# A change to a kernel

A Trainium2 kernel in raw Bass. Each change is traced through the code before it is run; then its result is given, and at the end why.

## The inputs

From the reference program:

~~~python
D_MODEL = 1024
BATCH = 1
SEQ = 256
DEPTH = 2
N_EVEN = (DEPTH + 1) // 2
N_ODD = DEPTH // 2
EPS = 1e-6
ATTN_WIDTH = D_MODEL // 2
CONV_WIDTH = D_MODEL // 2
DA_HEADS = 4
DA_HEAD_DIM = ATTN_WIDTH // (2 * DA_HEADS)
DA_V_DIM = 2 * DA_HEAD_DIM
Q_BLOCK = 128
CONV_KERNEL = 31
CONV_GROUPS = 8
AB_IN_WIDTH = 3 * ATTN_WIDTH + 2 * CONV_WIDTH
HGRN_HEADS = 8
HGRN_KDIM = D_MODEL // HGRN_HEADS
HGRN_VDIM = D_MODEL // HGRN_HEADS
HGRN_CHUNK = 32
HGRN_IN_WIDTH = 4 * D_MODEL
FFN_DENSE = 2816
N_EXPERTS = 8
TOP_K = 2
FFN_EXPERT = 3584
kernel_name = 'hybrid_diffattn_conformer_hgrn2_moe'
_drawn_inputs = setup_inputs
def setup_inputs(seed: int = 0) -> dict:
    key = jax.random.key(seed)
    ks = jax.random.split(key, 22)
    def normal(k, shape, scale):
        return jax.random.normal(k, shape, jnp.float32) * scale
    def gain(k, shape):
        return 1.0 + normal(k, shape, 0.02)
    return {
        'x': normal(ks[0], (BATCH, SEQ, D_MODEL), 1.0),
        'mix_norm': gain(ks[1], (DEPTH, D_MODEL)),
        'ffn_norm': gain(ks[2], (DEPTH, D_MODEL)),
        'ab_w_in': normal(ks[3], (N_EVEN, D_MODEL, AB_IN_WIDTH), D_MODEL ** -0.5),
        'ab_w_out': normal(ks[4], (N_EVEN, ATTN_WIDTH + CONV_WIDTH, D_MODEL), (ATTN_WIDTH + CONV_WIDTH) ** -0.5),
        'da_q_gain': gain(ks[5], (N_EVEN, DA_HEAD_DIM)),
        'da_k_gain': gain(ks[6], (N_EVEN, DA_HEAD_DIM)),
        'da_lambda': normal(ks[7], (N_EVEN, 4, DA_HEAD_DIM), 0.1),
        'da_subln': gain(ks[8], (N_EVEN, DA_V_DIM)),
        'conv_dw': normal(ks[9], (N_EVEN, CONV_KERNEL, CONV_WIDTH), CONV_KERNEL ** -0.5),
        'conv_dw_bias': normal(ks[10], (N_EVEN, CONV_WIDTH), 0.01),
        'conv_gn_gain': gain(ks[11], (N_EVEN, CONV_WIDTH)),
        'conv_gn_bias': normal(ks[12], (N_EVEN, CONV_WIDTH), 0.01),
        'hgrn_w_in': normal(ks[13], (N_ODD, D_MODEL, HGRN_IN_WIDTH), D_MODEL ** -0.5),
        'hgrn_lb_logits': normal(ks[14], (N_ODD, HGRN_HEADS * HGRN_KDIM), 0.5),
        'hgrn_norm': gain(ks[15], (N_ODD, D_MODEL)),
        'hgrn_w_out': normal(ks[16], (N_ODD, D_MODEL, D_MODEL), D_MODEL ** -0.5),
        'ffn_w_in': normal(ks[17], (N_EVEN, D_MODEL, 2 * FFN_DENSE), D_MODEL ** -0.5),
        'ffn_w_out': normal(ks[18], (N_EVEN, FFN_DENSE, D_MODEL), FFN_DENSE ** -0.5),
        'moe_router': normal(ks[19], (N_ODD, D_MODEL, N_EXPERTS), D_MODEL ** -0.5),
        'moe_w_in': normal(ks[20], (N_ODD, N_EXPERTS, D_MODEL, 2 * FFN_EXPERT), D_MODEL ** -0.5),
        'moe_w_out': normal(ks[21], (N_ODD, N_EXPERTS, FFN_EXPERT, D_MODEL), FFN_EXPERT ** -0.5),
    }
def setup_inputs(seed=0):
    import zlib
    import numpy as np
    out = dict(_drawn_inputs(seed))
    spreads = {}
    factors = {'da_k_gain': 9.224,
     'conv_dw_bias': 3.763,
     'conv_gn_gain': 13.393,
     'conv_gn_bias': 26.574,
     'hgrn_norm': 28.762,
     'da_subln': 6.353,
     'ffn_norm': 6.685}
    for name, (base, spread) in spreads.items():
        noise = np.random.default_rng([zlib.crc32(name.encode()), seed]).standard_normal(out[name].shape)
        drawn = base * np.exp(spread * noise) if base else spread * noise
        out[name] = __import__('jax').numpy.asarray(drawn.astype(out[name].dtype))
    for name, factor in factors.items():
        out[name] = (out[name] * factor).astype(out[name].dtype)
    return out
~~~

## The kernel

This version passes the check below. Parts that the changes do not touch are left out, as marked.

~~~python
import math
from contextlib import ExitStack
import concourse.bass as bass
from concourse import mybir
ALU = mybir.AluOpType
ACT = mybir.ActivationFunctionType
AX = mybir.AxisListType
F32 = mybir.dt.float32
F32R = mybir.dt.float32r
BF16 = mybir.dt.bfloat16
I8 = mybir.dt.int8
I32 = mybir.dt.int32
P = 128
T = 256
TT = T // P
D = 1024
KC = D // P
UC = 256
UNIT = KC * UC
OC = UNIT // D
# ... lines 21 to 23 left out
HEADS = 4
HD = 64
TAPS = 31
PE_TAPS = 15
HH = 8
# ... lines 29 to 34 stand in the diff
U_AB_OUT, N_OUT = 10, 4
U_FFN = 14
FFN_STEPS = 11
U_HG_IN, N_HG_IN = U_FFN + 3 * FFN_STEPS, 16
U_HG_OUT = U_HG_IN + N_HG_IN
U_MOE = U_HG_OUT + N_OUT
MC = 512
KH = KC // 2
MOE_STEPS = 7
STEP_UNITS = 6
MOE_UNITS = NE * MOE_STEPS * STEP_UNITS
# ... lines 46 to 49 left out
C_MIX, C_FFN, C_HN, C_LB, C_DWB, C_GG, C_GB, C_SUB, C_QG, C_KG = 0, 16, 32, 40, 48, 52, 56, 60, 61, 62
# ... lines 51 to 56 left out
def build(nc, A, out):
    with ExitStack() as ctx:
        def sb(name, shape, dt=F32):
            return ctx.enter_context(nc.sbuf_tensor(name, shape, dt))
        def sem(name):
            return ctx.enter_context(nc.semaphore(name))
        bank = ctx.enter_context(nc.psum_tensor("bank", [P, 8, 512], F32))
        sb("lead", [P, 96])
        raw = sb("raw", [P, R, UNIT])
        w_h = sb("w_h", [P, S, UNIT], F32R)
        w_l = sb("w_l", [P, S, UNIT], F32R)
        x = sb("x", [P, TT, D])
        xn = sb("xn", [P, TT, D])
        h_hl = sb("h_hl", [P, 2, KC, T], F32R)
        h_h, h_l = h_hl[:, 0, :, :], h_hl[:, 1, :, :]
        ident = sb("ident", [P, P])
        mean_all = sb("mean_all", [P, P])
        mean_64 = sb("mean_64", [P, P])
        before_b = sb("before_b", [P, P], BF16)
        ones_b = sb("ones_b", [P, P], BF16)
# ... lines 77 to 82 stand in the diff
        n_stat = sb("n_stat", [P, 4, 5, TT])
        router = sb("router", [P, KC, NE])
        flag = sb("flag", [P, 1], I32)
        warm = sb("warm", [P, 16])
        ident_h = sb("ident_h", [P, P], BF16)
        sb("spare", [P, 16])
        def phase(items):
            made = []
            with ExitStack() as inner:
                for n, shape, dt in items:
                    made.append(inner.enter_context(nc.sbuf_tensor(n, shape, dt)))
            return made
        (diag_b, ident_b, mask_b, conv_y, sig, q_raw, sq, rs, q_t, k_t, v_n,
         p_0, p_1, w_t, conv_in, lam, smx, nmx, ssum, rsum, par_rows, dw_rows, lam_rows, lam_prod, mix_rows) = phase([
            ("diag_b", [P, 2 * PE_TAPS - 16, P], F32), ("ident_b", [P, P], BF16), ("mask_b", [P, P], BF16),
            ("conv_y", [P, 4, T], F32),
            ("sig", [P, 512], F32), ("q_raw", [P, 4, 512], F32), ("sq", [P, 2, 512], F32), ("rs", [P, 2, 512], F32),
            ("q_t", [P, 2, HEADS, T], F32), ("k_t", [P, HEADS, T], F32), ("v_n", [P, TT, 512], F32),
            ("p_0", [P, 2, HEADS, P], F32), ("p_1", [P, 2, HEADS, T], F32), ("w_t", [P, HEADS, 384], F32),
            ("conv_in", [P, 4, TAPS - 1 + T], F32), ("lam", [P, 8], F32),
# ... lines 103 to 105 left out
        gate_f, up_f, silu_g, act_f, act_h, act_l = phase([
            ("gate_f", [P, 512], F32), ("up_f", [P, 512], F32), ("silu_g", [P, 512], F32), ("act_f", [P, 512], F32),
            ("act_h", [P, 2, 512], F32R), ("act_l", [P, 2, 512], F32R)])
        key_t, qry_t, val_n, lf_h, lf_l, att, dq, dk, decay, span, lmask, lb = phase([
            ("key_t", [P, HH, T], F32), ("qry_t", [P, HH, T], F32), ("val_n", [P, TT, D], F32),
            ("lf_h", [P, TT, D], F32R), ("lf_l", [P, TT, D], F32R), ("att", [P, HH, 3, P], F32),
# ... lines 112 to 118 stand in the diff
            ("ma_h", [P, 2, MC], F32R), ("ma_l", [P, 2, MC], F32R), ("y_h", [P, D], F32R), ("y_l", [P, D], F32R),
            ("h_f", [P, TT, KC, P], F32), ("logit", [P, 12, 2, NE], F32), ("pick", [P, 12, 2], F32),
# ... lines 121 to 127 stand in the diff
        def diag(n):
            return diag_a[:, n, :] if n < 16 else diag_b[:, n - 16, :]
        def qk_inv_of(i):
            return rs[:, i, :] if i < 2 else p_0[:, i - 2, :, :].rearrange("p h t -> p (h t)")
        gate_t = xn[:].rearrange("p a (b t) -> p (a b) t", t=T)
# ... lines 133 to 139 left out
        w_in = [sem(f"w_in{i}") for i in range(R)]
        w_high, w_used = sem("w_high"), sem("w_used")
        w_low = sem("w_low")
        x_in = [sem(f"x_in{tt}") for tt in range(TT)]
        par_in, lam_in, rout_in, r_gain = sem("par_in"), sem("lam_in"), sem("rout_in"), sem("r_gain")
        mix_in, mix_t, mix_cp = sem("mix_in"), sem("mix_t"), sem("mix_cp")
        half_high, half_low = sem("half_high"), sem("half_low")
        par_in_pool = sem("par_in_pool")
        par_t, par_cp = sem("par_t"), sem("par_cp")
        const, dve_const = sem("const"), sem("dve_const")
        n_sq, n_eps, n_rms, n_rs, n_xn, n_t, n_high, n_low = (
            sem(f"n_{k}") for k in "sq eps rms rs xn t high low".split())
        o_part, x_add = sem("o_part"), sem("x_add")
        lam_d, lam_e, sub_g, lb_d = sem("lam_d"), sem("lam_e"), sem("sub_g"), sem("lb_d")
        c_s, c_g, c_y, c_diag, c_pe, c_sum = (sem(k) for k in "c_s c_g c_y c_diag c_pe c_sum".split())
        qk_raw, qk_sq, qk_ms, qk_ln, qk_rs, q_n, v_cp = (sem(k) for k in "qk_raw qk_sq qk_ms qk_ln qk_rs q_n v_cp".split())
        s_sc, s_mx, s_nm, s_ex, s_rc, s_p0, s_w = (sem(k) for k in "s_sc s_mx s_nm s_ex s_rc s_p0 s_w".split())
        a_t, a_wt, a_o, a_sq, a_ms, a_ln, a_rs, a_of, a_h, a_l = (sem(f"a_{k}") for k in "t wt o sq ms ln rs of h l".split())
        g_m, g_c, g_sq, g_v, g_ln, g_rs, g_n, g_s, g_h, g_l = (sem(f"g_{k}") for k in "m c sq v ln rs n s h l".split())
        f_silu, f_mul, f_high, f_low = (sem(f"f_{k}") for k in "silu mul high low".split())
        f_gate, f_up = sem("f_gate"), sem("f_up")
        hg_ev, hg_d, hg_ln, hg_t, hg_h, hg_l, hg_gg, hg_z = (sem(f"hg_{k}") for k in "ev d ln t h l gg z".split())
        hd, hd_cp, sp_d, sp_e, sp_m, sp_k, sp_s, sp_c0, sp_c1 = (sem(k) for k in "hd hd_cp sp_d sp_e sp_m sp_k sp_s sp_c0 sp_c1".split())
        o_o, o_sq, o_ms, o_ln, o_rs, o_n, o_g, o_h, o_l = (sem(f"o_{k}") for k in "o sq ms ln rs n g h l".split())
        r_act, r_dve, r_lg, r_d, r_e, r_rank, r_flag = (sem(f"r_{k}") for k in "act dve lg d e rank flag".split())
        x_t, x_high, x_rest, x_mid, x_low, r_pad = (sem(k) for k in "x_t x_high x_rest x_mid x_low r_pad".split())
        m_sel, m_gat, m_pt, m_scat, m_hh, m_hl = (sem(f"m_{k}") for k in "sel gat pt scat hh hl".split())
# ... lines 167 to 172 stand in the diff
            return w.rearrange("(c p) f -> p c f", p=P)
        def out_rows(w):
            return w.rearrange("(s c p) d -> s p c d", p=P, c=OC)
        ab_in, ab_out = in_cols(A["ab_w_in"][0]), out_rows(A["ab_w_out"][0])
        ffn_in, ffn_out = in_cols(A["ffn_w_in"][0]), out_rows(A["ffn_w_out"][0])
        hg_in, hg_out = in_cols(A["hgrn_w_in"][0]), out_rows(A["hgrn_w_out"][0])
# ... lines 179 to 195 left out
        def moe_experts(r, body, fori):
            u, n0 = U_MOE + r * MOE_UNITS + 4, r * NE
            s0 = n0 * MOE_STEPS
            def expert(e, at, rounds, parity, last):
                for j in range(MOE_STEPS):
                    body(e=e, n=e + n0, q=e + 1 if r else 0, j=j, s=e * MOE_STEPS + (s0 + j), u0=u + (at * MOE_STEPS + j) * STEP_UNITS, rounds=rounds,
                         hb=parity, b=(parity + j) % 2, first=at == 0, last=last)
# ... lines 203 to 217 left out
        def split_high(act, u0, rounds=0):
# ... lines 219 to 221 left out
            act.activation(w_h[:, u0 % S, :], raw[:, u0 % R, :], ACT.Copy).then_inc(w_high, 1)
# ... lines 223 to 227 left out
        def param_rows(eng, done, *rows):
            for src, at in rows:
                v = src.rearrange("l (c p) -> (l c) p", p=P)
                eng.dma_start(par_rows[at:at + v.shape[0], :], v).then_inc(done, 16)
        @block.gpsimd
        def _(pool):
            made = [0]
            def step(ins):
                made[0] += 1
                ins.then_inc(const, 1)
                pool.wait_ge(const, made[0])
            def select(view, pattern, base, cm, op=ALU.is_ge, fill=0.0):
                step(pool.affine_select(out=view, in_=view, compare_op=op, fill=fill, base=base, pattern=pattern,
                                        channel_multiplier=cm))
# ... lines 242 to 251 left out
            with nc.allow_non_contiguous_dma(reason="small parameters, loaded once"):
                param_rows(pool, par_in_pool, (A["conv_dw_bias"], C_DWB), (A["conv_gn_gain"], C_GG), (A["conv_gn_bias"], C_GB))
                pool.dma_start(lam_rows[:], A["da_lambda"].rearrange("o a b -> o (a b)").to_broadcast([P, 4 * HD])).then_inc(lam_in, 16)
                pool.dma_start(router[:], A["moe_router"][0].rearrange("(c p) e -> p c e", p=P)).then_inc(rout_in, 16)
# ... lines 256 to 268 left out
            select(earlier[:], [[0, TT], [1, NE], [-1, NE]], -1, 0)
            for r in range(2):
                step(pool.iota(slot_no[:, r, :], pattern=[[1, P]], base=CAP * r + 1, channel_multiplier=0,
                               allow_small_or_imprecise_dtypes=True))
                if CAP < P:
# ... lines 274 to 279 stand in the diff
                for k in range(PE_TAPS):
                    col = (TAPS - PE_TAPS + k) * 4 + 2 + c
                    pool.tensor_scalar(diag(c * PE_TAPS + k), ident[:], dw[:, col:col + 1], None, ALU.mult).then_inc(c_diag, 1)
            pool.wait_ge(o_part, 1)
            step(pool.memset(span[:].bitcast(F32), 1.0))
# ... lines 285 to 292 left out
                    select(v[:, :, 0, :], [[2 * h, nb], [0, h]], h - 1, -1)
                v = lmask[:, n, :].rearrange("p (b s r) -> p b s r", s=2, r=h)
                step(pool.memset(v[:, :, 1, :], 1))
                select(v[:, :, 1, :], [[-2 * h, nb], [0, h]], 0, 1)
                select(v[:, :, 1, :], [[2 * h, nb], [0, h]], h - 1, -1)
# ... lines 298 to 303 stand in the diff
                                       ALU.mult).then_inc(hg_gg, 1)
            pool.wait_ge(hg_ev, 15)
            gate_gain(range(HH - 2))
            pool.wait_ge(hg_z, 2)
            pool.wait_ge(hg_d, 12)
# ... lines 309 to 319 left out
                    elif tt == 0:
                        ins = pool.tensor_tensor(level_of(dk, g, li), k, level_of(decay, g, li), ALU.mult)
                ins.then_inc(sp_k, 1)
            pool.wait_ge(hg_ev, 20)
            gate_gain((HH - 2, HH - 1))
# ... lines 325 to 333 stand in the diff
                for tt in range(TT):
                    if k:
                        pool.wait_ge(y_add, tt + 1)
                    pool.indirect_dma_start(out=x_g[:, tt, :], out_offset=None, in_=y_rows,
                                            in_offset=bass.IndirectOffsetOnAxis(ap=row_i[:, k, tt:tt + 1], axis=0)).then_inc(y_in[tt], 16)
        @block.sync
        def _(sp):
            for tt in range(TT):
                sp.dma_start(x[:, tt, :], A["x"][0, tt * P:(tt + 1) * P, :]).then_inc(x_in[tt], 16)
            load(sp, U_AB_IN, as_in, ab_in[:, :, AB_ORDER[0]:AB_ORDER[0] + UC])
            sp.wait_ge(const, n_const["rows"])
            with nc.allow_non_contiguous_dma(reason="small parameters, loaded once"):
                sp.dma_start(dw_rows[0:TAPS * 4, :], A["conv_dw"].rearrange("o k (c p) -> (o k c) p", p=P)).then_inc(par_in, 16)
                param_rows(sp, par_in, (A["ffn_norm"], C_FFN), (A["hgrn_norm"], C_HN), (A["hgrn_lb_logits"], C_LB))
# ... lines 348 to 398 left out
        def _(dve):
            dve.memset(eps[:], EPS).then_inc(dve_const, 1)
            def add_part(n, tt, half):
# ... lines 402 to 406 left out
                dve.tensor_tensor(v, bank[:, 4 + 2 * tt + half, :], v, ALU.add).then_inc(x_add, 1)
            def norm_eps(n, tt):
                dve.wait_ge(n_sq, 4 * n + 2 * tt + 1)
                dve.tensor_scalar(n_stat[:, n, 2, tt:tt + 1], n_stat[:, n, 0, tt:tt + 1], 1.0 / D, EPS, ALU.mult, ALU.add).then_inc(n_eps, 1)
            def norm_root(n, tt):
                dve.wait_ge(n_rms, TT * n + tt + 1)
                dve.reciprocal(n_stat[:, n, 4, tt:tt + 1], n_stat[:, n, 3, tt:tt + 1]).then_inc(n_rs, 1)
            def norm_scale(n, tt):
                norm_root(n, tt)
                dve.wait_ge(n_rs, TT * n + tt + 1)
                for half in range(2):
                    v = slice(half * 512, (half + 1) * 512)
                    dve.tensor_scalar(xn[:, tt, v], x[:, tt, v], n_stat[:, n, 4, tt:tt + 1], None, ALU.mult).then_inc(n_xn, 1)
# ... lines 420 to 482 left out
            dve.tensor_reduce(lam[:, 0:2], lam_prod[:], AX.X, ALU.add).then_inc(lam_d, 1)
# ... lines 484 to 487 left out
            def conv_taps(i, first, end):
                if first == 0:
                    dve.wait_ge(c_g, i + 1)
                    for c in (2 * i, 2 * i + 1):
                        dve.tensor_scalar(conv_y[:, c, :], conv_in[:, c, 0:T], dw[:, c:c + 1], par[:, C_DWB + c:C_DWB + c + 1],
                                          ALU.mult, ALU.add).then_inc(c_y, 1)
                    first = 1
                with dve.Fori(first, end) as k:
                    for c in (0, 1):
                        ch = 2 * i + c
                        dve.wait_ge(c_y, k * 2 + (2 * TAPS * i + c - 1))
                        dve.scalar_tensor_tensor(out=conv_y[:, ch, :], in0=conv_in[:, ch, bass.ds(k, T)],
                                                 scalar=dw[:, bass.ds(k * 4 + ch, 1)], in1=conv_y[:, ch, :],
                                                 op0=ALU.mult, op1=ALU.add).then_inc(c_y, 1)
# ... lines 502 to 526 left out
            dve.tensor_scalar(lam[:, 5:6], lam[:, 4:5], -LAM_INIT, None, ALU.add).then_inc(lam_d, 1)
            def row_max(b):
                n, w, idx = (4, P, 4 * b) if b < 2 else (2, T, 8 + 2 * (b - 2))
                dve.wait_ge(s_sc, b + 1)
                dve.tensor_reduce(smx[:, idx:idx + n], bank[:, 2 + b, 0:n * w].rearrange("p (n w) -> p n w", n=n),
                                  AX.X, ALU.max).then_inc(s_mx, 1)
                dve.wait_ge(s_mx, b + 1)
                dve.tensor_scalar(nmx[:, idx:idx + n], smx[:, idx:idx + n], -HD ** -0.5, None, ALU.mult).then_inc(s_nm, 1)
            def weights(qt, pr):
# ... lines 536 to 541 left out
                for h in range(HEADS):
                    dve.wait_ge(s_p0, 4 * qt + h + 1)
                    dve.scalar_tensor_tensor(out=pr[:, 0, h, :], in0=pr[:, 1, h, :], scalar=rsum[:, 8 * qt + 4 + h:8 * qt + 5 + h],
                                             in1=pr[:, 0, h, :], op0=ALU.mult, op1=ALU.add).then_inc(s_w, 1)
# ... lines 546 to 564 left out
            dve.tensor_tensor(conv_y[:, 2:4, :], bank[:, 0, :].rearrange("p (a t) -> p a t", a=2), conv_y[:, 2:4, :],
                              ALU.add).then_inc(c_sum, 1)
# ... lines 567 to 641 left out
            dve.tensor_scalar(lb[:, 4, :], lb[:, 0, :], -1.0, 1.0, ALU.mult, ALU.add).then_inc(lb_d, 1)
# ... lines 643 to 645 left out
            for i in range(N_HG_IN - 1):
                if i < 4:
                    dve.wait_ge(hg_ev, 2 * i + 2)
                    for h in (2 * i, 2 * i + 1):
                        dve.tensor_scalar(log_f[:, h, :], log_f[:, h, :], lb[:, 4, h:h + 1], lb[:, 0, h:h + 1],
                                          ALU.mult, ALU.add).then_inc(hg_z, 1)
# ... lines 652 to 662 left out
            def own(q):
                tt, hq = q // 2, q % 2
                dve.wait_ge(hd, q + 1)
                dve.tensor_tensor(att[:, 4 * hq:4 * hq + 4, 2 * tt, :], bank[:, 2 + q, :].rearrange("p (h t) -> p h t", h=4),
                                  ident[:].unsqueeze(1).to_broadcast([P, 4, P]), ALU.mult).then_inc(hd_cp, 1)
# ... lines 668 to 733 left out
            dve.memset(chosen[:], 0.0).then_inc(r_pad, 1)
            residual_router()
            done = [0]
            def step(ins):
                done[0] += 1
                ins.then_inc(r_d, 1)
                dve.wait_ge(r_d, done[0])
# ... lines 741 to 747 left out
            dve.tensor_tensor(above[:, 0, :, :, :], other, mine, ALU.is_gt).then_inc(r_d, 1)
# ... lines 749 to 756 left out
            step(dve.scalar_tensor_tensor(out=rank[:].rearrange("p (a e) -> p a e", a=TT)[:, :, 0:NE],
                                          in0=bank[:, 4, 0:P].rearrange("p (a e) -> p a e", a=TT)[:, :, 0:NE], scalar=1.0,
                                          in1=chosen[:, 1:3, 0:NE], op0=ALU.add, op1=ALU.mult))
            def gates():
                for k in range(2):
                    step(dve.tensor_scalar(logit[:, 4 + k, :, :], logit[:, 1, :, :], float(k), None, ALU.is_equal))
                step(dve.tensor_reduce(pick[:, 0, :], logit[:, 0, :, :], AX.X, ALU.max))
                step(dve.scalar_tensor_tensor(out=logit[:, 3, :, :], in0=logit[:, 4, :, :], scalar=-3.0e38, in1=logit[:, 0, :, :],
                                              op0=ALU.mult, op1=ALU.add))
                step(dve.tensor_reduce(pick[:, 1, :], logit[:, 3, :, :], AX.X, ALU.max))
                step(dve.tensor_tensor(pick[:, 4, :], pick[:, 1, :], pick[:, 0, :], ALU.subtract))
                n_const["exp"] = done[0]
            def combine():
                dve.wait_ge(r_e, 1)
                step(dve.tensor_scalar(pick[:, 6, :], pick[:, 5, :], 1.0, None, ALU.add))
                step(dve.reciprocal(pick[:, 7, :], pick[:, 6, :]))
                step(dve.tensor_tensor(pick[:, 8, :], pick[:, 5, :], pick[:, 7, :], ALU.mult))
                step(dve.tensor_tensor(logit[:, 7, :, :], logit[:, 4, :, :], wide(pick[:, 7, :]), ALU.mult))
                step(dve.tensor_tensor(logit[:, 8, :, :], logit[:, 5, :, :], wide(pick[:, 8, :]), ALU.mult))
                step(dve.tensor_tensor(comb[:].rearrange("p (a e) -> p a e", a=TT)[:, :, 0:NE], logit[:, 7, :, :], logit[:, 8, :, :], ALU.add))
            def choose(e, r, b):
# ... lines 778 to 795 stand in the diff
                    dve.scalar_tensor_tensor(out=x[:, tt, :], in0=x_g[:, tt, :], scalar=row_w[:, 2 + k, tt:tt + 1], in1=x[:, tt, :],
                                             op0=ALU.mult, op1=ALU.add).then_inc(y_add, 1)
            def overflow():
                step(dve.tensor_tensor(logit[:, 10, 0, :], logit[:, 9, 0, :], logit[:, 9, 1, :], ALU.add))
                step(dve.tensor_reduce(pick[:, 9, 0:1], logit[:, 10, 0, :], AX.X, ALU.max))
                step(dve.tensor_scalar(pick[:, 10, 0:1], pick[:, 9, 0:1], CAP + 0.5, None, ALU.is_gt))
                dve.tensor_copy(flag[:], pick[:, 10, 0:1]).then_inc(r_flag, 1)
            def residual_part(e, q, tt, half, bk, done):
                dve.wait_ge(m_sc, q * 4 + done)
                v = x[:, tt, half * 512:(half + 1) * 512]
                dve.scalar_tensor_tensor(out=v, in0=bank[:, bk, :], scalar=comb[:, bass.ds(e + tt * (NE + 1), 1)], in1=v,
                                         op0=ALU.mult, op1=ALU.add).then_inc(m_add, 1)
# ... lines 808 to 830 left out
            def moe_body(e, n, q, j, s, u0, rounds, hb, b, first, last):
# ... lines 832 to 834 left out
                scattered = turn[0] == 1 and not first
# ... lines 836 to 838 left out
                if j == 4 and not last:
                    gather_low(n + 1, 1 - hb)
                split_low(dve, u0 + 3, rounds)
                moe_low(s, b)
                split_low(dve, u0 + 4, rounds)
                if j in (1, 2) and scattered:
# ... lines 845 to 858 stand in the diff
                if j in (1, 2) and scattered:
                    residual_part(e - 1, q - 1, j - 1, 1, 6, 2 * j)
                if final:
                    moe_low(s + 1, 1 - b)
                split_low(dve, u0 + 7, rounds)
                if not final:
                    split_low(dve, u0 + 8, rounds)
            turn = [0]
            def moe_round(r):
                turn[0] = r
                u = U_MOE + r * MOE_UNITS
                n0, s0 = r * NE, r * NE * MOE_STEPS
                if r:
                    dve.wait_ge(m_pt, 1)
                choose(0, r, 0)
                if r == 0:
                    split_low(dve, u + 1)
                    dve.wait_ge(r_rank, 2)
                    step(dve.tensor_copy(logit[:, 9, :, :], bank[:, 3, 0:P].rearrange("p (a e) -> p a e", a=TT)[:, :, 0:NE]))
# ... lines 878 to 901 left out
        def _(act):
# ... lines 903 to 906 left out
            act.dma_start(mix_rows[:], A["mix_norm"].rearrange("l (c p) -> (l c) p", p=P)).then_inc(mix_in, 16)
            act.wait_ge(dve_const, 1)
            table(ACT.Sqrt)
            act.wait_ge(const, n_const["rows"])
            with nc.allow_non_contiguous_dma(reason="small parameters, loaded once"):
                param_rows(act, par_in, (A["da_subln"], C_SUB))
                for c in (0, 1):
                    act.dma_start(par_rows[C_QG:C_QG + 1, c * HD:(c + 1) * HD], A["da_q_gain"]).then_inc(par_in, 16)
                    act.dma_start(par_rows[C_KG:C_KG + 1, c * HD:(c + 1) * HD], A["da_k_gain"]).then_inc(par_in, 16)
            def norm_rms(n, tt):
                act.wait_ge(n_sq, 4 * n + 2 * tt + 2)
                act.wait_ge(n_eps, TT * n + tt + 1)
                act.activation(n_stat[:, n, 3, tt:tt + 1], n_stat[:, n, 1, tt:tt + 1], ACT.Sqrt, scale=1.0 / D,
                               bias=n_stat[:, n, 2, tt:tt + 1]).then_inc(n_rms, 1)
            def norm_square(n, tt, half):
# ... lines 922 to 927 left out
                act.activation(xn[:, tt, v], x[:, tt, v], ACT.Square, accum_out=n_stat[:, n, half, tt:tt + 1]).then_inc(n_sq, 1)
# ... lines 929 to 935 left out
            def token_high(tt):
                act.wait_ge(n_rs, TT * 3 + tt + 1)
                act.activation(x_b[:, 0, tt, :], x[:, tt, :], ACT.Copy, scale=n_stat[:, 3, 4, tt:tt + 1]).then_inc(x_high, 1)
            def token_mid(tt):
                act.wait_ge(x_rest, tt + 1)
                act.activation(x_b[:, 1, tt, :], x_g[:, tt, :], ACT.Copy).then_inc(x_mid, 1)
            def norm_high(n, col, parts=range(4)):
                for j in parts:
                    act.wait_ge(n_t, 4 * n + j + 1)
                    b = 4 + j
                    for c in range(2):
                        act.activation(h_h[:, 2 * j + c, :], bank[:, b, c * T:(c + 1) * T], ACT.Copy,
                                       scale=par[:, col + 2 * j + c:col + 2 * j + c + 1]).then_inc(n_high, 1)
            def inv_rms(n, count, src, dst, ready, ln, rs_sem, before=None):
# ... lines 950 to 954 left out
                for i in range(n, n + count):
                    act.wait_ge(ln, i + 1)
                    act.activation(dst(i), dst(i), ACT.Exp, scale=-0.5).then_inc(rs_sem, 1)
            norm_sums(0)
            for half in range(2):
                v = slice(half * UNIT // 2, (half + 1) * UNIT // 2)
                act.wait_ge(w_in[0], 16)
                act.activation(w_h[:, 0, v], raw[:, 0, v], ACT.Copy).then_inc((half_high, w_high)[half], 1)
# ... lines 963 to 967 left out
            def values(u):
                act.activation(v_n[:, :, (u - 8) * UC:(u - 7) * UC], bank[:, AB_BANK[u], :].rearrange("p (a f) -> p a f", a=TT),
                               ACT.Copy).then_inc(v_cp, 1)
            for u in range(N_AB_IN):
# ... lines 972 to 976 left out
                if 4 <= u < 8:
# ... lines 978 to 980 left out
                    act.activation(q_raw[:, i, :], bank[:, AB_BANK[u], :], ACT.Copy).then_inc(qk_raw, 1)
# ... lines 982 to 1001 left out
            def scaled(qt, pr):
                act.wait_ge(s_rc, 2 * qt + 1)
                for h in range(HEADS):
                    act.activation(pr[:, 0, h, :], pr[:, 0, h, :], ACT.Copy,
                                   scale=rsum[:, 8 * qt + h:8 * qt + h + 1]).then_inc(s_p0, 1)
# ... lines 1007 to 1013 left out
            for h in range(HEADS):
                act.wait_ge(a_t, h + 1)
                act.activation(w_t[:, h, :], bank[:, 2 + h, 0:384], ACT.Copy).then_inc(a_wt, 1)
# ... lines 1017 to 1021 left out
            for b in range(2):
                act.wait_ge(a_of, b + 1)
                act.activation(h_h[:, 2 * b:2 * b + 2, :], q_raw[:, b, :].rearrange("p (a t) -> p a t", a=2), ACT.Copy).then_inc(a_h, 1)
# ... lines 1025 to 1031 left out
            for b in range(2):
# ... lines 1033 to 1037 left out
                act.activation(h_h[:, 4 + 2 * b:6 + 2 * b, :], conv_y[:, 2 * b:2 * b + 2, :], ACT.Copy).then_inc(g_h, 1)
# ... lines 1039 to 1049 left out
            def ffn_high(s0, j2, s_par):
# ... lines 1051 to 1053 left out
                act.activation(act_h[:, s_par, :], act_f[:], ACT.Copy).then_inc(f_high, 1)
# ... lines 1055 to 1081 left out
            for i in range(N_HG_IN - 1):
# ... lines 1083 to 1087 left out
                if i < 4:
                    act.activation(log_f[:, c:c + 2, :], src, ACT.Sigmoid).then_inc(hg_ev, 1)
                    act.activation(key_t[:, c:c + 2, :], src, ACT.Sigmoid, scale=-1.0).then_inc(hg_ev, 1)
# ... lines 1091 to 1096 left out
                else:
                    act.activation(val_n[:, :, (i - 11) * UC:(i - 10) * UC], src, ACT.Copy).then_inc(hg_ev, 1)
# ... lines 1099 to 1104 left out
                if i == 13:
                    for q in range(4):
                        act.wait_ge(hg_t, q + 1)
                        tt, hq = q // 2, q % 2
                        act.activation(lf_h[:, tt, hq * 512:(hq + 1) * 512], bank[:, 2 + q, :], ACT.Copy).then_inc(hg_h, 1)
# ... lines 1110 to 1122 left out
            def head_root(j):
                act.wait_ge(o_ln, j + 1)
                act.activation(o_inv(j), o_inv(j), ACT.Exp, scale=-0.5).then_inc(o_rs, 1)
            def head_high(j):
                act.wait_ge(o_g, j + 1)
                act.activation(out_h[:, 2 * j:2 * j + 2, :], o_nrm(j).rearrange("p (a t) -> p a t", a=2), ACT.Copy).then_inc(o_h, 1)
# ... lines 1129 to 1157 left out
            act.wait_ge(x_t, 3)
            act.activation(h_f[:, 1, 0:4, :], bank[:, 2, :].rearrange("p (c t) -> p c t", c=4), ACT.Copy).then_inc(r_act, 1)
            token_high(1)
            token_mid(0)
# ... lines 1162 to 1167 stand in the diff
                    if k % w == 0:
                        act.wait_ge(m_gat, k // w + 1 if len(banks) == 4 else n * 2 + (k // w + 3))
                    act.activation(hs_h[:, b, k, :], bank[:, banks[k // w], (k % w) * P:(k % w + 1) * P], ACT.Copy,
                                   scale=par[:, C_FFN + 8 + k:C_FFN + 9 + k]).then_inc(m_hh, 1)
# ... lines 1172 to 1176 left out
            def moe_high(s, b):
                act.wait_ge(m_t, s + 1)
                act.activation(ma_h[:, b, :], bank[:, 2, :], ACT.Copy).then_inc(m_ah, 1)
            def out_rows(n, i, used):
# ... lines 1181 to 1186 left out
                act.activation(y_f[:, i * 512:(i + 1) * 512], bank[:, 3 + i, :], ACT.Copy).then_inc(y_cp, 1)
            def out_high(n, i, used):
# ... lines 1189 to 1192 left out
                act.activation(y_h[:, i * 512:(i + 1) * 512], bank[:, 3 + i, :], ACT.Copy).then_inc(m_yh, 1)
            def moe_body(e, n, q, j, s, u0, rounds, hb, b, first, last):
# ... lines 1195 to 1202 left out
                if j == 4 and (turn[0] or last):
                    act.wait_ge(m_pt, q + 1)
                    if turn[0]:
                        act.wait_ge(m_sc, q * 4)
                    act.activation(scat[:], bank[:, 7, 0:T], ACT.Copy).then_inc(m_scat, 1)
# ... lines 1208 to 1211 left out
                if j == 1 and turn[0] == 0 and first:
                    act.wait_ge(r_d, n_const["exp"])
                    act.activation(pick[:, 5, :], pick[:, 4, :], ACT.Exp).then_inc(r_e, 1)
# ... lines 1215 to 1222 left out
            turn = [0]
            def moe_round(r):
                turn[0] = r
                u = U_MOE + r * MOE_UNITS
                n0, s0 = r * NE, r * NE * MOE_STEPS
                if r:
                    act.activation(m_silu[:, 0:1], eps[:], ACT.Silu)
# ... lines 1230 to 1236 stand in the diff
                split_high(act, u + 6)
                moe_experts(r, moe_body, act.Fori)
                for i in range(2):
                    out_high(n0 + NE - 1, i, u + MOE_UNITS)
# ... lines 1241 to 1246 left out
        def _(pe):
# ... lines 1248 to 1251 left out
            def keep_warm(n, b):
                for _ in range(n):
                    pe.matmul(bank[:, b, :].rearrange("p (a t) -> p a t", a=4), ident_h[:],
                              ident_h[:].unsqueeze(1).to_broadcast([P, 4, P]), start=True, stop=True)
# ... lines 1256 to 1338 left out
            pe.transpose(bank[:, 0, 0:2 * KC], mix_rows[:], ident[0:2 * KC, 0:2 * KC]).then_inc(mix_t, 1)
            norm_turn(0)
            keep_warm(4, 3)
            def parameters():
                pe.wait_ge(par_in, 16 * 9)
                pe.wait_ge(par_in_pool, 16 * 3)
                pe.transpose(bank[:, 2, 0:P], par_rows[:], ident[:]).then_inc(par_t, 1)
                pe.transpose(bank[:, 3, 0:P], dw_rows[:], ident[:]).then_inc(par_t, 1)
# ... lines 1347 to 1376 left out
            def conv_part(c, k0, k1):
                pe.wait_ge(c_diag, (c + 1) * PE_TAPS)
                for k in range(k0, k1):
                    first = TAPS - PE_TAPS + k
# ... lines 1381 to 1385 left out
            for h in range(HEADS):
# ... lines 1387 to 1389 left out
                pe.transpose(bank[:, 2 + h, 2 * P:3 * P], p_1[:, 0, h, P:2 * P], ident[:]).then_inc(a_t, 1)
# ... lines 1391 to 1531 left out
            for tt in range(TT):
                pe.wait_ge(x_add, 8 + 2 * tt + 2)
                for b in range(2):
                    for c in range(4):
                        last = pe.transpose(bank[:, 2 * tt + b, c * P:(c + 1) * P], x[:, tt, (4 * b + c) * P:(4 * b + c + 1) * P], ident[:])
                    last.then_inc(x_t, 1)
            pe.wait_ge(r_gain, 1)
            for tt in range(TT):
                for c in range(KC):
                    if c % 4 == 0:
                        pe.wait_ge(*((r_act, 1) if (tt, c) == (1, 0) else (r_dve, 2 * tt + c // 4 + 1 - tt)))
                    last = pe.matmul(bank[:, 5, tt * NE:(tt + 1) * NE], h_f[:, tt, c, :], router[:, c, :],
                                     start=c + tt == 0, stop=c == KC - 1, skip_group_check=True)
            last.then_inc(r_lg, 1)
            keep_warm(4, 7)
            pe.wait_ge(r_d, n_const["sel"])
            pe.matmul(bank[:, 4, 0:P], before_b[:], chosen[:, 1:3, :], start=True, stop=False)
# ... lines 1549 to 1556 stand in the diff
                        for tt in range(TT):
                            for part in range(3):
                                last = pe.matmul(bank[:, 5 + i, c * P:(c + 1) * P], x_b[:, part, tt, f], sel[:, b, tt, :],
                                                 start=tt == 0 and part == 0, stop=tt == 1 and part == 2, skip_group_check=True)
                    last.then_inc(m_gat, 1)
            def gather_first():
                def rows(i, parts, first, final):
                    for c in range(2):
                        f = slice((2 * i + c) * P, (2 * i + c + 1) * P)
                        for tt in range(TT):
                            for part in parts:
                                last = pe.matmul(bank[:, FIRST_BANKS[i], c * P:(c + 1) * P], x_b[:, part, tt, f], sel[:, 0, tt, :],
                                                 start=first and c + tt + part == 0, stop=final and tt == 1, skip_group_check=True)
                    return last
                pe.wait_ge(x_mid, TT)
                pe.wait_ge(m_sel, 2)
                for i in range(4):
                    rows(i, (0, 1), True, False)
                pe.wait_ge(x_low, TT)
                for i in range(4):
                    rows(i, (2,), False, True).then_inc(m_gat, 1)
            def turn_selection(b):
                for tt in range(TT):
                    last = pe.matmul(bank[:, 7, tt * P:(tt + 1) * P], sel[:, b, tt, :], ident_h[:], start=True, stop=True)
                last.then_inc(m_pt, 1)
# ... lines 1582 to 1600 left out
            def moe_out(u0, j, half_unit, b, rounds):
                wait_split(pe, u0, rounds)
                wh, wl = as_out(w_h, u0 % S), as_out(w_l, u0 % S)
                first, last_unit = j == 0 and half_unit == 0, j == MOE_STEPS - 1 and half_unit == 1
                for half in range(2):
                    v = slice(half * 512, (half + 1) * 512)
                    for c in range(OC):
                        t = slice((half_unit * OC + c) * P, (half_unit * OC + c + 1) * P)
                        last = three(bank[:, 3 + half, :], ma_h[:, b, t], ma_l[:, b, t], wh[:, c, v], wl[:, c, v],
                                     first and c == 0, last_unit and c == OC - 1)
# ... lines 1611 to 1613 left out
            def moe_body(e, n, q, j, s, u0, rounds, hb, b, first, last):
                final, end = last and j == MOE_STEPS - 2, last and j == MOE_STEPS - 1
                if not end:
                    if j == 4:
                        if not last:
                            if turn[0]:
# ... lines 1620 to 1626 stand in the diff
                            turn_selection(hb)
                    nb = hb
                    if j == MOE_STEPS - 1:
                        nb = 1 - hb
                        pe.wait_ge(m_hl, n * KC + 2 * KC)
# ... lines 1632 to 1638 left out
                if j == 0 and not first:
                    pe.wait_ge(*((m_yl, q * 2) if turn[0] else (y_cp, n * 2)))
# ... lines 1641 to 1645 left out
                if j in (0, 1) and turn[0] and not first:
# ... lines 1647 to 1652 left out
            turn = [0]
            def moe_round(r):
                turn[0] = r
                u = U_MOE + r * MOE_UNITS
# ... lines 1657 to 1663 stand in the diff
                    moe_in(u + half, 0, half, 0, 0, fresh=n0)
                if r:
                    pe.wait_ge(m_mul, s0)
                for half in range(2):
# ... lines 1668 to 1696 left out
~~~

## The check

Each version is built for the chip and then run in the instruction-level simulator with its race detector on. The run must end, and the outputs must be finite and agree with the reference within bounds. A version can fail by a data race, a semaphore race, a deadlock, NaN or inf, wrong values, a read of memory that it has not written, or a refusal by the build. The simulator fills memory that was never written with NaN and refuses most reads of bytes that still belong to an earlier tile.

## Change 1, to the kernel above

~~~diff
--- before.py
+++ after.py
@@ -29,6 +29,7 @@
 NE = 8
 CAP = 128
 NR = NE - 1
+SLOTS = NE * CAP
 LAM_INIT = 0.8 - 0.6 * math.exp(-0.3 * 0)
 NEG = -1.0e30
 U_AB_IN, N_AB_IN = 0, 10
@@ -77,6 +78,7 @@
         earlier = sb("earlier", [P, TT, NE, NE], I8)
         slot_no = sb("slot_no", [P, 2, P])
         row_no = sb("row_no", [P, NE])
+        spill_no = sb("spill_no", [P, 2, TT])
         par = sb("par", [P, P])
         dw = sb("dw", [P, P])
         eps = sb("eps", [P, 1])
@@ -112,7 +114,7 @@
             ("dq", [P, 2, 512], F32), ("dk", [P, 2, 512], F32), ("decay", [P, 2, 512], F32), ("span", [P, 5, 2, P], F32R),
             ("lmask", [P, 7, P], I8), ("lb", [P, 5, HH], F32)])
         (y_f, x_g, x_b, sel, scat, hs_h, hs_l, m_silu, m_act, ma_h, ma_l, y_h, y_l,
-         h_f, logit, pick, above, chosen, rank, comb, row_f, row_m, row_i, row_w) = phase([
+         h_f, logit, pick, above, chosen, rank, comb, row_f, row_m, row_i, row_w, row_v, slot_i) = phase([
             ("y_f", [P, D], F32), ("x_g", [P, TT, D], F32), ("x_b", [P, 3, TT, D], BF16),
             ("sel", [P, 2, TT, P], BF16), ("scat", [P, T], F32R),
             ("hs_h", [P, 2, KC, P], F32R), ("hs_l", [P, 2, KC, P], F32R), ("m_silu", [P, MC], F32), ("m_act", [P, MC], F32),
@@ -121,7 +123,9 @@
             ("above", [P, 2, TT, NE, NE], F32), ("chosen", [P, 3, 64], BF16),
             ("rank", [P, TT * (NE + 1)], F32), ("comb", [P, TT * (NE + 1)], F32),
             ("row_f", [P, TT, NE], F32), ("row_m", [P, 4, TT, NE], F32),
-            ("row_i", [P, 2, TT], I32), ("row_w", [P, 4, TT], F32)])
+            ("row_i", [P, 2, TT], I32), ("row_w", [P, 4, TT], F32),
+            ("row_v", [P, 4, TT], F32), ("slot_i", [P, 2, TT], I32)])
+        x_rows = nc.dram_tensor("x_rows", (SLOTS + 2 * T, D), F32, kind="Internal").ap()
         y_rows = nc.dram_tensor("y_rows", (NR * P, D), F32, kind="Internal").ap()
         out_h, out_l = (v[:].rearrange("p a d -> p (a d)").rearrange("p (c t) -> p c t", t=T) for v in (lf_h, lf_l))
         diag_a = xn[:].rearrange("p a (b t) -> p (a b) t", t=P)
@@ -167,6 +171,8 @@
         m_si, m_mul, m_t, m_ah, m_al, m_yh, m_yl, m_sc, m_add, m_o = (sem(f"m_{k}") for k in "si mul t ah al yh yl sc add o".split())
         y_cp, y_out, y_row, y_add = (sem(f"y_{k}") for k in "cp out row add".split())
         y_in = [sem(f"y_in{tt}") for tt in range(TT)]
+        x_norm, slot_ok, x_sent, x_fill = (sem(k) for k in "x_norm slot_ok x_sent x_fill".split())
+        xe_in = [sem(f"xe_in{b}") for b in range(2)]
         stored = sem("stored")
         n_const = {}
         def in_cols(w):
@@ -274,6 +280,8 @@
                     step(pool.memset(slot_no[:, r, CAP:P], -5.0))
             step(pool.iota(row_no[:], pattern=[[P, NE]], base=-1, channel_multiplier=0,
                            allow_small_or_imprecise_dtypes=True))
+            step(pool.iota(spill_no[:], pattern=[[T, 2], [P, TT]], base=SLOTS, channel_multiplier=1,
+                           allow_small_or_imprecise_dtypes=True))
             n_const["early"] = made[0]
             pool.wait_ge(par_cp, 2)
             for c in range(2):
@@ -298,6 +306,8 @@
             select(span[:, 3, 1, :], [[-1, P]], -1, 1)
             select(span[:, 4, 1, :], [[1, P]], 0, -1)
             n_const["all"] = made[0]
+            for b in range(3):
+                pool.dma_start(x_rows[CAP + b * T:CAP + (b + 1) * T, :], A["x"][0]).then_inc(x_fill, 16)
             def gate_gain(heads):
                 for h in heads:
                     pool.tensor_scalar(gate_t[:, h, :], gate_t[:, h, :], par[:, C_HN + h:C_HN + h + 1], None,
@@ -325,9 +335,25 @@
             for tt in range(TT):
                 pool.wait_ge(x_mid, tt + 1)
                 pool.tensor_tensor(x_b[:, 2, tt, :], x_g[:, tt, :], x_b[:, 1, tt, :], ALU.subtract).then_inc(x_low, 1)
+            pool.wait_ge(x_norm, TT)
+            pool.wait_ge(x_fill, 16 * 3)
+            for k in range(2):
+                pool.wait_ge(slot_ok, k + 1)
+                for tt in range(TT):
+                    pool.indirect_dma_start(out=x_rows, out_offset=bass.IndirectOffsetOnAxis(ap=slot_i[:, k, tt:tt + 1], axis=0),
+                                            in_=xn[:, tt, :], in_offset=None).then_inc(x_sent, 16)
+            pool.wait_ge(x_sent, 16 * 2 * TT)
+            def expert_rows(e):
+                pool.dma_start(x_g[:, e % 2, :], x_rows[e * CAP:(e + 1) * CAP, :]).then_inc(xe_in[e % 2], 16)
+            expert_rows(1)
+            expert_rows(2)
             for e in range(NR):
                 pool.wait_ge(y_cp, 2 * e + 2)
                 pool.dma_start(y_rows[e * P:(e + 1) * P, :], y_f[:]).then_inc(y_out, 16)
+                if e + 3 < NE - 1:
+                    pool.wait_ge(m_gat, 2 * (e + 1) + 4)
+                    expert_rows(e + 3)
+            pool.wait_ge(m_gat, 2 * (NR - 1) + 4)
             pool.wait_ge(y_out, 16 * NR)
             pool.wait_ge(y_row, 2)
             for k in range(2):
@@ -778,18 +804,27 @@
                 for tt in range(TT):
                     dve.tensor_scalar(sel[:, b, tt, :], slot_no[:, r, :], rank[:, bass.ds(e + tt * (NE + 1), 1)], None,
                                       ALU.is_equal).then_inc(m_sel, 1)
-            def rows():
+            def slots():
                 ranks = rank[:].rearrange("p (a e) -> p a e", a=TT)[:, :, 0:NE]
                 step(dve.tensor_scalar(row_m[:, 0, :, :], ranks, CAP + 0.5, None, ALU.is_lt))
-                dve.tensor_tensor(row_f[:], ranks, row_no[:].unsqueeze(1).to_broadcast([P, TT, NE]), ALU.add).then_inc(r_d, 1)
-                done[0] += 1
+                step(dve.tensor_tensor(row_f[:], ranks, row_no[:].unsqueeze(1).to_broadcast([P, TT, NE]), ALU.add))
                 for k in range(2):
-                    step(dve.tensor_tensor(row_m[:, 1 + k, :, 0:NR], logit[:, 4 + k, :, 0:NR], row_m[:, 0, :, 0:NR], ALU.mult))
+                    step(dve.tensor_tensor(row_m[:, 1 + k, :, :], logit[:, 4 + k, :, :], row_m[:, 0, :, :], ALU.mult))
+                    step(dve.tensor_tensor(row_m[:, 3, :, :], row_m[:, 1 + k, :, :], row_f[:], ALU.mult))
+                    dve.tensor_reduce(row_v[:, k, :], row_m[:, 1 + k, :, :], AX.X, ALU.max).then_inc(r_d, 1)
+                    done[0] += 1
+                    step(dve.tensor_reduce(row_w[:, k, :], row_m[:, 3, :, :], AX.X, ALU.add))
+                    step(dve.scalar_tensor_tensor(out=row_v[:, 2 + k, :], in0=row_v[:, k, :], scalar=0.5, in1=spill_no[:, k, :],
+                                                  op0=ALU.is_lt, op1=ALU.mult))
+                    dve.tensor_tensor(slot_i[:, k, :], row_v[:, 2 + k, :], row_w[:, k, :], ALU.add).then_inc(slot_ok, 1)
+            def rows():
+                for k in range(2):
                     step(dve.tensor_tensor(row_m[:, 3, :, 0:NR], row_m[:, 1 + k, :, 0:NR], row_f[:, :, 0:NR], ALU.mult))
+                    dve.tensor_reduce(row_v[:, k, :], row_m[:, 1 + k, :, 0:NR], AX.X, ALU.add).then_inc(r_d, 1)
+                    done[0] += 1
                     step(dve.tensor_reduce(row_w[:, k, :], row_m[:, 3, :, 0:NR], AX.X, ALU.add))
                     dve.tensor_copy(row_i[:, k, :], row_w[:, k, :]).then_inc(y_row, 1)
-                    step(dve.tensor_reduce(row_w[:, 2 + k, :], row_m[:, 1 + k, :, 0:NR], AX.X, ALU.add))
-                    step(dve.tensor_tensor(row_w[:, 2 + k, :], row_w[:, 2 + k, :], pick[:, 7 + k, :], ALU.mult))
+                    step(dve.tensor_tensor(row_w[:, 2 + k, :], row_v[:, k, :], pick[:, 7 + k, :], ALU.mult))
             def row_sums(k):
                 for tt in range(TT):
                     dve.wait_ge(y_in[tt], 16 * (k + 1))
@@ -845,14 +880,16 @@
                     residual_part(e - 1, q - 1, j - 1, 0, 5, 2 * j - 1)
                 if j in (1, 3) and turn[0] == 0 and last:
                     row_sums(j // 2)
-                if j < 4 and turn[0] == 0 and first:
-                    (gates, overflow, combine, rows)[j]()
-                if j == 3 and not last:
-                    if turn[0] == 0:
-                        dve.wait_ge(m_gat, n * 2 + 2)
-                    else:
-                        dve.wait_ge(m_pt, q)
-                    choose(e + 1, turn[0], 1 - hb)
+                if j == 0 and turn[0] == 0 and first:
+                    gates()
+                    slots()
+                if j in (1, 2, 3) and turn[0] == 0 and first:
+                    (overflow, combine, rows)[j - 1]()
+                if j == 3 and turn[0] and not last:
+                    dve.wait_ge(m_pt, q)
+                    choose(e + 1, 1, 1 - hb)
+                if j == 3 and turn[0] == 0 and e == NE - 2:
+                    choose(NE - 1, 0, 1 - hb)
                 split_low(dve, u0 + 5, rounds)
                 mul_after(s + 1, u0 + 3, rounds)
                 split_low(dve, u0 + 6, rounds)
@@ -1162,6 +1199,8 @@
             token_mid(1)
             split_high(act, U_MOE + 2)
             table(ACT.Silu)
+            def token_norm(tt):
+                act.activation(xn[:, tt, :], x[:, tt, :], ACT.Copy, scale=n_stat[:, 3, 4, tt:tt + 1]).then_inc(x_norm, 1)
             def gather_high(n, b, banks=(5, 6)):
                 w = KC // len(banks)
                 for k in range(KC):
@@ -1230,7 +1269,11 @@
                     for i in range(3):
                         split_high(act, u + i)
                 gather_high(n0, 0, (5, 6) if r else FIRST_BANKS)
+                if r == 0:
+                    token_norm(0)
                 split_high(act, u + 3)
+                if r == 0:
+                    token_norm(1)
                 split_high(act, u + 4)
                 moe_gate(s0, u + 1, 0)
                 split_high(act, u + 5)
@@ -1549,8 +1592,14 @@
             pe.matmul(bank[:, 4, 0:P], ones_b[:], chosen[:, 0:2, :], start=False, stop=True).then_inc(r_rank, 1)
             pe.matmul(bank[:, 3, 0:P], ones_b[:], chosen[:, 1:3, :], start=True, stop=True).then_inc(r_rank, 1)
             keep_warm(3, 7)
-            def gather(n, b):
-                pe.wait_ge(m_sel, n * 2 + 2)
+            def turn_rows(e):
+                pe.wait_ge(xe_in[e % 2], 16 * ((e + 1) // 2))
+                for i in range(2):
+                    for c in range(4):
+                        last = pe.transpose(bank[:, 5 + i, c * P:(c + 1) * P], x_g[:, e % 2, (4 * i + c) * P:(4 * i + c + 1) * P], ident[:])
+                    last.then_inc(m_gat, 1)
+            def gather(n, b, chosen_no):
+                pe.wait_ge(m_sel, chosen_no * 2)
                 for i in range(2):
                     for c in range(4):
                         f = slice((4 * i + c) * P, (4 * i + c + 1) * P)
@@ -1620,7 +1669,10 @@
                                 pe.wait_ge(m_add, q * 4)
                             elif not first:
                                 pe.wait_ge(m_hl, n * KC + KC)
-                            gather(n + 1, 1 - hb)
+                            if turn[0] == 0 and e + 1 < NE - 1:
+                                turn_rows(e + 1)
+                            else:
+                                gather(n + 1, 1 - hb, q + 3 if turn[0] else 2)
                         if turn[0]:
                             pe.wait_ge(m_scat, q)
                         if turn[0] or last:
@@ -1657,7 +1709,7 @@
                 n0, s0 = r * NE, r * NE * MOE_STEPS
                 if r:
                     pe.wait_ge(m_add, 4)
-                    gather(n0, 0)
+                    gather(n0, 0, 3)
                 else:
                     gather_first()
                 for half in range(2):
~~~

### Trace

1. Inventory, in the diff's order.
- `SLOTS` = 1024, and constant `spill_no` [P,2,TT].
- `row_v`, `slot_i` join the last phase. DRAM `x_rows` is (1536, 1024).
- Semaphores `x_norm`, `slot_ok`, `x_sent`, `x_fill`, `xe_in[2]`.
- Pool: one iota, three fills of `x_rows`, four scatters from `xn`, row loads into `x_g`, waits on `m_gat`.
- DVE: `slots()` split from `rows()`, and `choose` reduced in round 0.
- ACT: `token_norm` writes `xn`.
- PE: `turn_rows` writes banks 5 and 6 with transposes; `gather` takes a choice number.

2. Slot numbers. `row_no` is 128e-1 and a chosen rank starts at 1, so token rank 1 of expert 3 gives 384 and rank 128 gives 511. `spill_no` is 1024 + 256k + 128tt + p, at most 1535, the last row of `x_rows`. When the chosen rank exceeds 128, `row_m[:, 0]` is 0. Both the sum and the max are then 0, `is_lt` 0.5 gives 1, and the slot is the spill row. Otherwise the spill term is 0. All values are exact in fp32 and are written to I32. Each (expert, rank) pair is one token and each spill row is unique, so no scatter repeats an index, which the Trainium skill's DMA page demands of an indirect scatter.

3. DVE order inside `slots()`. Is a statistic read too early? The first reduce into `row_v[:, k, :]` is counted in `done` but not waited for. The next instruction reads `row_m[:, 3]`, already waited for, and its own wait covers both counts. `scalar_tensor_tensor` reads `row_v` after that wait and is itself a `step`, so the add that writes `slot_i` sees finished inputs. For k=1, `row_m[:, 3]` is rewritten after its reader was waited for. `row_w[:, 0]` is rewritten in `rows()` two steps of j later, behind many waited DVE instructions on a FIFO engine.

4. `rows()` no longer builds the masks. `row_m[:, 1]`, `[:, 2]` and `row_f` come from `slots()` at j=0, and nothing shown rewrites them before j=3. `row_w[:, 2+k]` reads `row_v[:, k]` behind the wait on the following reduce. `pick[:, 7+k]` comes from `combine` at j=2, as `(overflow, combine, rows)[j - 1]` keeps the old places. `n_const["exp"]` is still set at the end of `gates()`, so ACT's exp at j=1 has its count.

5. Is `spill_no` made before DVE reads it? It is inside `step` before `n_const["early"]`, next to `row_no`, and before all `n_const["all"]` constants. The DVE wait lines on `const` are left out; counts by name move with the extra step.

6. Are all `x_rows` bytes read written? Fills b=0,1,2 cover rows 128..383, 384..639, 640..895. Loads are made for experts 1 to 6, rows 128..895. Those ranges agree exactly. Unused slots hold finite input rows; their outputs in `y_rows` have no token, and `row_w[2+k]` is 0 for dropped choices. `x_fill` is waited to 48 before any scatter, and `x_sent` to 64 before any load. Both are full totals, so the shared count cannot be met early. The four scatters overlap in time but name different rows; whether the detector judges an indirect write by its true rows is not shown.

7. `xn` as scatter source. ACT writes both halves with `x_norm`, and Pool waits for 2. `norm_square` shows ACT using `xn` as scratch for norms, so an earlier reader of `gate_t` had to be ordered before that ACT write. `x` and `n_stat[:, 3, 4]` were already read by `token_high`. Later adds into `x` by `row_sums` wait for `y_in`, which Pool issues after `x_norm`. No other printed line reads `xn` in this phase.

8. `x_g` as landing buffer. Its old readers are `token_mid` on ACT and Pool's subtract into `x_b[:, 2]`. Does anything order Pool's own subtract before `expert_rows(1)`? Queue order is not completion. `gather_first` waits `x_low` 2, `gather_high` waits its `m_gat`, and `token_norm` follows on ACT. Thus `x_norm` 2 implies the subtract ended. `token_mid` precedes it on ACT. The DVE write precedes `x_rest`.

9. Load counts. Expert 1 waits `xe_in[1]` 16, expert 2 `xe_in[0]` 16, expert 3 `xe_in[1]` 32, expert 4 `xe_in[0]` 32, experts 5 and 6 48. Each parity's next load follows the previous one's consumption, so no two DMAs share a count in flight.

10. Buffer reuse. `gather_first` leaves `m_gat` 4; expert e's transposes bring it to 4+2e. Pool at e=0 waits 6 (expert 1 turned) before loading 3 into the same half; e=3 waits 12 before loading 6. Before the final gathers it waits 2*6+4 = 16, all six turned. ACT's wait in `gather_high` is n*2+3 then n*2+4: 5 and 6 for n=1, still right.

11. Deadlock? PE at expert 0, j=4 needs `xe_in[1]`. That needs `slot_ok` from DVE at j=0 and `x_norm` from the ACT prologue; neither waits for j=4. Expert 3 is needed at expert 2, j=4. Its load waits `y_cp` 2 and `m_gat` 6, both reached by expert 1. Expert 6 is needed at expert 5, j=4; its load waits `y_cp` 8 (expert 3) and `m_gat` 12 (expert 4). `y_out` for each e is issued before that iteration's new wait. No circle appears.

12. Banks 5 and 6. For later experts the wait `m_hl, n * KC + KC` stands. For the first, the old `m_sel` wait is gone. `xe_in[1]` follows `slot_ok`, which follows the DVE prologue, and `x_norm`, which follows ACT's `gather_high`. Those cover earlier readers of the banks in the printed lines. The fp32 transposes write four 128-column parts in each bank, as other fp32 transposes here do, giving feature by slot like `gather`.

13. `sel` counts. Round 0 chooses expert 0 (2 increments) and expert 7 at e=6, j=3 (4). `gather(..., 2)` waits 4. With parity 0 at e=6 it fills `sel[1]`, and `turn_selection(hb)` for expert 7 reads the same half. Round 1's first choice is number 3, wait 6; for e+1, number e+4 = q+3. The removed `m_gat` wait protected a `sel` half that round 0 no longer rewrites.

14. Does `e` stay a Python integer in round 0? `xe_in[e % 2]` and `e == NE - 2` need it. The loop is in left-out lines 203 to 217. The new tests look at `turn[0]` first, so a register value in round 1 never reaches them. Round 0 is not visible, and no failure is shown.

15. Space grows by about 64 bytes per partition; the total cannot be formed.

16. Weighing: no printed line gives a fault. The riskiest access is the load into `x_g[:, e % 2, :]` under PE's reads, closed by `pool.wait_ge(m_gat, 2 * (e + 1) + 4)`. The remaining doubts are the hidden expert loop and the detector's treatment of overlapping scatters. The forecast is a pass.

Verdict before the run: it passes the check (chance of passing: 75 in 100).

### Result

The version passed the check. It also gave the right result on a Trainium2 chip.

## Why change 1 passed

A near version produced NaN or inf:

~~~text
NonfiniteError: x_rows has 68608 nan elements, 52.34375%
~~~

From that version to this one:

~~~diff
--- before.py
+++ after.py
@@ -172,5 +172,5 @@
         y_cp, y_out, y_row, y_add = (sem(f"y_{k}") for k in "cp out row add".split())
         y_in = [sem(f"y_in{tt}") for tt in range(TT)]
-        x_norm, slot_ok, x_sent = sem("x_norm"), sem("slot_ok"), sem("x_sent")
+        x_norm, slot_ok, x_sent, x_fill = (sem(k) for k in "x_norm slot_ok x_sent x_fill".split())
         xe_in = [sem(f"xe_in{b}") for b in range(2)]
         stored = sem("stored")
@@ -307,4 +307,6 @@
             select(span[:, 4, 1, :], [[1, P]], 0, -1)
             n_const["all"] = made[0]
+            for b in range(3):
+                pool.dma_start(x_rows[CAP + b * T:CAP + (b + 1) * T, :], A["x"][0]).then_inc(x_fill, 16)
             def gate_gain(heads):
                 for h in heads:
@@ -335,4 +337,5 @@
                 pool.tensor_tensor(x_b[:, 2, tt, :], x_g[:, tt, :], x_b[:, 1, tt, :], ALU.subtract).then_inc(x_low, 1)
             pool.wait_ge(x_norm, TT)
+            pool.wait_ge(x_fill, 16 * 3)
             for k in range(2):
                 pool.wait_ge(slot_ok, k + 1)
~~~

The riskiest access is the block load `x_rows[e * CAP:(e + 1) * CAP, :]`. It always moves 128 rows, while the scatters write only as many rows as tokens chose that expert, and `x_rows` is new Internal DRAM that nothing else initialises.

Loads are made for experts 1 to 6, rows 128 to 895. The three fills `x_rows[CAP + b * T:CAP + (b + 1) * T, :]` start at 128, 384 and 640 with 256 rows each, so they cover exactly those rows with finite input. `pool.wait_ge(x_fill, 16 * 3)` then keeps a late fill from overwriting a scattered row.

The near version lacks the fills, their semaphore and that wait. Its message counts 68608 elements, which is 67 rows of 1024; 67 of 128 is 52.34375%. So one load read 67 rows never written, and 61 rows had been scattered. The message does not name the expert.

Filler rows are harmless: no token's index points at their outputs, and a dropped choice has mask 0 in `row_w[:, 2 + k, :]`. The rule, that memory never written is filled with NaN, comes from the check and the message. Ordering by the full semaphore count comes from the Trainium skill's DMA page.

The trace in hindsight. The forecast was right. Step 6 decided it: it matched the filled rows 128..895 with the loaded ones and closed the fill-to-scatter order on `x_fill` 48; the near run confirms that the unwritten rows were a real risk. Step 16 ranked another access, the load into `x_g` under PE's reads, as the riskiest; the near run does not bear that ranking out. Step 3 is false in "two steps of j later": `slots()` runs at j=0 and `rows()` at j=3, three later. Steps 5, 8 and 14 leaned on left-out lines for the DVE constant wait, the DVE write of `x_g` and the expert loop; step 7 inferred the order of earlier `xn` readers. The pass settles for the checker the doubts about overlapping scatters and the hidden loop; the chip gave the right result too.

To carry over. When a data-dependent scatter into new DRAM replaces a computed gather, check that every row of the fixed-size block read later is written beforehand, and that the filler writes have fully completed before the scatter starts.
